# Encoder layer with convolution, differential attention, spatial gating and feed-forward branches

A Trainium2 kernel in Tile, and a series of changes to it. Each change is traced through the code, then its result is given.

The weights listed in `specs` arrive through `load_to` in that order, are split into a rounded `hi` and a remainder `lo`, and their products are built by `mm3` from three matmuls that accumulate in a PSUM bank. The convolution branch writes each gated channel block into `apad`, and `conv` draws its 31 taps a few at a time on the Vector engine beside the attention and gating work. `conv_norm` transposes and normalises the convolved tokens into `ys`, and `conv_silu` transposes them back into `ch` and `cl` for the merge. The branches are summed in `mix`, projected and normalised, and the feed-forward part forms block sums in views of `f` to use seven products in place of eight. Tile dependences order the engines, tensor instructions are kept in program order, and buffers of one tag share their slots in the order of first writes.

## The inputs

The reference program's inputs, by name, type and shape:

~~~text
x: float32 [1, 512, 1024]
norm_mix_pre: float32 [1, 1024]
norm_mix_post: float32 [1, 1024]
w_in: float32 [1, 1024, 10240]
b_gate: float32 [1, 3072]
conv_w: float32 [1, 31, 1024]
conv_b: float32 [1, 1024]
conv_ln_g: float32 [1, 1024]
conv_ln_b: float32 [1, 1024]
lam_q1: float32 [1, 64]
lam_k1: float32 [1, 64]
lam_q2: float32 [1, 64]
lam_k2: float32 [1, 64]
subln_g: float32 [1, 128]
sgu_ln_g: float32 [1, 1024]
sgu_ln_b: float32 [1, 1024]
sgu_w: float32 [1, 8, 128, 128]
sgu_b: float32 [1, 8, 128]
w_proj_conv: float32 [1, 1024, 1024]
w_proj_attn: float32 [1, 1024, 1024]
w_proj_sgu: float32 [1, 1024, 1024]
w_out: float32 [1, 1024, 1024]
norm_ffn_pre: float32 [1, 1024]
norm_ffn_post: float32 [1, 1024]
w_ffn_up: float32 [1, 1024, 4096]
w_ffn_down: float32 [1, 4096, 1024]
~~~

## The kernel

This version passes the check below. Parts that the changes do not touch are left out, as marked.

~~~python
from contextlib import ExitStack
import concourse.bass as bass
import concourse.tile as tile
from concourse import mybir
from concourse.masks import make_identity
from concourse._compat import with_exitstack
F32 = mybir.dt.float32
F32R = mybir.dt.float32r
AF = mybir.ActivationFunctionType
ALU = mybir.AluOpType
AX = mybir.AxisListType
PSUM = bass.MemoryType.PSUM
DRAM = bass.MemoryType.DRAM
P = 128
S = 512
D = 1024
KT = D // P
TT = S // P
H = 8
DFF = 4096
FT = DFF // P
CK = 31
PAD = 15
EPS = 1e-6
LAM_INIT = 0.2
SCALE = 64 ** -0.5
BIG = 2.0 ** 64
LATE = {1: [2], 3: [3], 5: [4], 6: [5], 7: [6, 7]}
AHEAD = 5
CONVG = 11
NORM = 1
TURN = {(2, 2): 0, (3, 2): 1, 1: 2, 2: 3}
W0AT = 1
LOWP = 3000
SHIFT = 112
ZA, ZB, QO, KO, VO, SU, SV, GL = 0, 1024, 2048, 3072, 4096, 5120, 6144, 7168
@with_exitstack
def encoder_layer(ctx: ExitStack, tc: tile.TileContext, a: dict, out: bass.AP):
    nc = tc.nc
    vec, act, pool = nc.vector, nc.scalar, nc.gpsimd
    class pe:
        @staticmethod
        def matmul(*args, **kw):
            return tc.keep_in_program_order(nc.tensor.matmul(*args, **kw))
        @staticmethod
        def transpose(*args, **kw):
            return tc.keep_in_program_order(nc.tensor.transpose(*args, **kw))
    def mk(name, bufs=1, **kw):
        return tc.tile_pool(name=name, bufs=bufs, reuse_waits="tile", **kw)
    def f32(ap):
        return ap.bitcast(F32)
    def split_psum(hi, lo, ps):
        act.activation(hi, ps, AF.Copy)
        return vec.tensor_tensor(lo, ps, f32(hi), op=ALU.subtract)
    x = a["x"]
    wv = {n: a[n].rearrange("(kt p) c -> p kt c", p=P)
          for n in ("w_in", "w_proj_conv", "w_proj_attn", "w_proj_sgu", "w_out", "w_ffn_up", "w_ffn_down")}
    def cols(n, c0):
        return wv[n][:, :, c0:c0 + P]
    def rows(n, k0, c0):
        return wv[n][:, k0:k0 + 2, c0:c0 + 512]
    def rows4(n, k0, c0):
        return wv[n][:, k0:k0 + 4, c0:c0 + 256]
    specs = []
    late = {h: [] for h in range(H)}
    late.update(LATE)
    GLU_LATE = sum(len(l) for l in late.values())
    for c in range(KT - GLU_LATE):
        specs += [cols("w_in", ZB + c * P), cols("w_in", ZA + c * P)]
    def spec_v(pr):
        return [rows4("w_in", k, VO + pr * 256) for k in (0, 4)]
    def spec_qk(h):
        return [cols("w_in", QO + h * P), cols("w_in", KO + h * P)]
    specs += spec_v(0) + spec_qk(0)
    for h in range(H):
        if h + 1 < H:
            specs += spec_qk(h + 1)
        if h % 2 == 0 and h + 2 < H:
            specs += spec_v(h // 2 + 1)
        for c in late[h]:
            specs += [cols("w_in", ZB + c * P), cols("w_in", ZA + c * P)]
    for nh in range(2):
        specs += [rows("w_in", k, SV + nh * 512) for k in range(0, KT, 2)]
    for n in range(KT):
        specs += [cols("w_proj_attn", n * P), cols("w_in", GL + D + n * P)]
    for g in range(KT):
        specs += [cols("w_in", SU + g * P)]
    for n in range(KT):
        specs += [cols("w_proj_sgu", n * P), cols("w_in", GL + 2 * D + n * P)]
    EARLY = 6
    specs += [cols("w_in", GL + n * P) for n in range(EARLY)]
    for n in range(KT):
        specs += [cols("w_in", GL + n * P)] if n >= EARLY else []
        specs += [cols("w_proj_conv", n * P)]
    xp = {"pool": None, "set": range(len(specs) + 4, len(specs) + 9)}
    for nh in range(2):
        specs += [rows("w_out", k, nh * 512) for k in range(0, KT, 2)]
    PLAIN = 4
    for n in range(PLAIN):
        specs += [cols("w_ffn_up", n * P)]
    def pad(stack, name, n):
        stack.enter_context(mk(name)).tile([P, n // 4], F32, tag=name, name=name)
    pad(ctx, "pad0", 384)
    wp = ctx.enter_context(mk("wp"))
    loaded = []
    taken = [0]
    def load_to(n):
        while len(loaded) < min(n, len(specs)):
            if len(loaded) in xp["set"] and xp["pool"] is None:
                break
            src = specs[len(loaded)]
            m = src.shape[2]
            raw = wp.tile([P, 1024], F32, tag="raw", bufs=3, name="w_raw")
            p, n_ = (xp["pool"], 5) if len(loaded) in xp["set"] else (wp, 3)
            hi = p.tile([P, 1024], F32R, tag="hi", bufs=n_, name="w_hi")
            lo = p.tile([P, 1024], F32R, tag="lo", bufs=n_, name="w_lo")
            nc.sync.dma_start(raw.rearrange("p (k c) -> p k c", c=m), src)
            act.activation(hi, raw, AF.Copy)
            vec.tensor_tensor(lo, raw, f32(hi[:, :]), op=ALU.subtract)
            loaded.append((hi.rearrange("p (k c) -> p k c", c=m), lo.rearrange("p (k c) -> p k c", c=m)))
    def take(m=1, ahead=2):
        i = taken[0]
        taken[0] += m
        load_to(i + m + ahead)
        return loaded[i:i + m]
    cp = ctx.enter_context(mk("cp"))
    pad(ctx, "pad1", 448)
    hp = ctx.enter_context(mk("hp"))
    ps = {"pool": None, "a": 4, "b": 4}
    def banks(stack, na):
        ps.update(pool=stack.enter_context(mk(f"ps{na}", space=PSUM)), a=na, b=8 - na)
    def bank(tag):
        return ps["pool"].tile([P, 512], F32, tag=tag, bufs=ps[tag], name=f"ps_{tag}")
    ph = ExitStack()
    banks(ph, 4)
    ident = cp.tile([P, P], F32, tag="ident", name="ident")
    make_identity(nc, ident)
    eps_t = cp.tile([P, 1], F32, tag="eps", name="eps_t")
    pool.memset(eps_t, EPS)
    big = ExitStack()
    cq = big.enter_context(mk("cq"))
    eps_s = cq.tile([P, 1], F32, tag="epss", name="eps_s")
    pool.memset(eps_s, EPS * 2.0 ** -40)
    def bcast(p, tag, src, n):
        t = p.tile([P, n], F32, tag=tag, name=tag)
        pool.dma_start(t, src.partition_broadcast(P))
        return t
    def eps_with(p, ss, scale):
        e = p.tile([P, 1], F32, tag="rs_e", bufs=4, name="rs_e")
        vec.tensor_scalar(e, ss, scale, EPS, op0=ALU.mult, op1=ALU.add)
        return e
    def rstd_of(p, ss, scale, eps=EPS, eps_tile=None, n=1, steps=1):
        v = p.tile([P, n], F32, tag=f"rs_v{n}", bufs=4 if n == 1 else 1, name="rs_v")
        vec.tensor_scalar(v, ss, scale, eps, op0=ALU.mult, op1=ALU.add)
        s = p.tile([P, n], F32, tag=f"rs_s{n}", bufs=4 if n == 1 else 1, name="rs_s")
        act.activation(s, ss, AF.Sqrt, bias=eps_t if eps_tile is None else eps_tile, scale=scale)
        r = p.tile([P, n], F32, tag=f"rs_r{n}", bufs=4 if n == 1 else 1, name="rs_r")
        vec.reciprocal(r, s)
        for _ in range(steps):
            if n == 1:
                vec.scalar_tensor_tensor(s, v, r, r, op0=ALU.mult, op1=ALU.mult)
            else:
                vec.tensor_tensor(s, v, r, op=ALU.mult)
                vec.tensor_tensor(s, s, r, op=ALU.mult)
            vec.tensor_scalar(s, s, -0.5, 1.5, op0=ALU.mult, op1=ALU.add)
            vec.tensor_tensor(r, r, s, op=ALU.mult)
        return r
    def to_T(src, hi, lo, tt):
        for half in range(2):
            b = bank("b")
            for j in range(4):
                kt = half * 4 + j
                pe.transpose(b[:, j * P:(j + 1) * P], src[:, kt * P:(kt + 1) * P], ident)
            b3 = b.rearrange("p (k t) -> p k t", t=P)
            c = slice(half * 4, half * 4 + 4)
            tk = slice(tt * P, (tt + 1) * P)
            ev = act.activation(hi[:, c, tk], b3, AF.Copy)
            vec.tensor_tensor(lo[:, c, tk], b3, f32(hi[:, c, tk]), op=ALU.subtract)
        return ev.ins
    def mm3(o, s, m, first, last):
        pe.matmul(o, s[0], m[0], start=first, stop=False)
        pe.matmul(o, s[0], m[1], start=False, stop=False)
        pe.matmul(o, s[1], m[0], start=False, stop=last)
    def unit_gen(b, w, mov, tk=slice(0, S)):
        for kt in range(KT):
            mm3(b, [t[:, kt] for t in w], [t[:, kt, tk] for t in mov], kt == 0, kt == KT - 1)
            yield
    def run(g):
        for _ in g:
            pass
    def unit(b, w, mov):
        run(unit_gen(b, w, mov))
    def held(name, tag, dt, at=(0, 16)):
        return [hp.tile([P, KT // 2 * S + n], dt, tag=tag + h_, name=name)[:, o:o + KT // 2 * S]
                for h_, n, o in zip("ab", (112, 16), at)]
    class KOf:
        def __init__(self, two):
            self.two = [t.rearrange("p (k s) -> p k s", s=S) for t in two]
        def __getitem__(self, at):
            k = at[1]
            if isinstance(k, slice):
                j = k.start // (KT // 2)
                k = slice(k.start - j * (KT // 2), k.stop - j * (KT // 2))
            else:
                j, k = divmod(k, KT // 2)
            return self.two[j][(at[0], k) + tuple(at[2:])]
    hh = KOf(held("hh", "hh", F32R))
    hl = KOf(held("hl", "hl", F32R))
    with mk("p0") as p0:
        gpre = p0.tile([P, D], F32, tag="gpre", name="gpre")
        act.dma_start(gpre, a["norm_mix_pre"].partition_broadcast(P))
        warm = p0.tile([P, 1], F32, tag="warm", name="warm")
        act.activation(warm, eps_t, AF.Sqrt)
        zero = p0.tile([P, S], F32R, tag="zero", name="zero")
        vec.memset(f32(zero[:, :]), 0.0)
        def keep_warm(n):
            b = bank("b")
            for _ in range(n):
                pe.matmul(b, zero[:, 0:P], zero, start=True, stop=True)
        keep_warm(26)
        xt = []
        for t in range(TT):
            xx = p0.tile([P, D], F32, tag="xx", bufs=4, name="xx")
            nc.sync.dma_start(xx, x[t * P:(t + 1) * P, :])
            xt.append(xx)
            if t == W0AT:
                load_to(1)
        evac = {}
        def norm_x(t):
            sq = p0.tile([P, D], F32, tag="sq", bufs=2, name="sq")
            ss = p0.tile([P, 1], F32, tag="ss", bufs=4, name="ss")
            i = act.activation(sq, xt[t], AF.Square, accum_out=ss)
            if t > 1:
                tc.add_manual_dep(i.ins, evac[t - 2].name, mybir.DependencyInfo(
                    mybir.DependencyClass.NoSync, mybir.DependencyReason.DATA), reason="order")
            r = rstd_of(p0, ss, 1.0 / D)
            hs = p0.tile([P, D], F32, tag="hs", bufs=2, name="hs")
            vec.scalar_tensor_tensor(hs, xt[t], r, gpre, op0=ALU.mult, op1=ALU.mult)
            evac[t] = to_T(hs, hh, hl, t)
# ... lines 240 to 246 left out
        for n, w in enumerate(first):
# ... lines 248 to 252 left out
            else:
                run(unit_gen(fb[n][:, 0:256], w, hT, slice(0, 256)))
            if n < 2:
                norm_x(2 + n)
        for n, w in enumerate(first):
            run(unit_gen(fb[n][:, 256:512], w, hT, slice(256, 512)))
        rowsrc = [("conv_b", 8), ("conv_ln_g", 8), ("conv_ln_b", 8), ("b_gate", 24), ("subln_g", 1), ("sgu_b", 8)]
        prow = p0.tile([P, P], F32, tag="prow", name="prow")
        pool.memset(prow, 0.0)
        off, col = 0, {}
        for n, k in rowsrc:
            pool.dma_start(prow[off:off + k, :], a[n].rearrange("(r c) -> r c", c=P) if len(a[n].shape) == 1 else a[n])
            col[n] = off
            off += k
        cw = p0.tile([32, D], F32, tag="cw", name="cw")
        pool.memset(cw, 0.0)
        pool.dma_start(cw[0:CK, :], a["conv_w"])
        pcol = cq.tile([P, P], F32, tag="pcol", name="pcol")
        b = bank("b")
# ... lines 272 to 275 left out
        convw = cq.tile([P, KT, 32], F32, tag="convw", name="convw")
        vec.tensor_copy(convw, b[:, P:P + KT * 32].rearrange("p (k j) -> p k j", j=32))
        def pc(n, i=0):
            return pcol[:, col[n] + i:col[n] + i + 1]
        sub08 = cq.tile([P, 1], F32, tag="sub08", name="sub08")
        vec.tensor_scalar(sub08, pc("subln_g"), 1.0 - LAM_INIT, None, op0=ALU.mult)
    pad(big, "pad2", 160)
    cvp = big.enter_context(mk("cvp"))
    apad = cvp.tile([P, KT, S + 2 * PAD], F32, tag="apad", name="apad")
    pool.memset(apad[:, :, 0:PAD], 0.0)
    pool.memset(apad[:, :, PAD + S:], 0.0)
    pad(big, "pad3", 64)
    mixp = big.enter_context(mk("mixp"))
    def conv_taps():
        for c in range(KT):
            acc = cvp.tile([P, S], F32, tag="acc", name="acc")
            vec.tensor_scalar(acc, apad[:, c, CK - 1:CK - 1 + S], convw[:, c, CK - 1:CK], pc("conv_b", c),
                              op0=ALU.mult, op1=ALU.add)
            yield
            for j in range(CK - 2, -1, -1):
                o = acc if j else apad[:, c, 0:S]
                vec.scalar_tensor_tensor(o, apad[:, c, j:j + S], convw[:, c, j:j + 1], acc,
                                         op0=ALU.mult, op1=ALU.add)
                yield
    taps = conv_taps()
    def conv(n, behind):
        with tc.issue_after(behind.ins):
            keep = tc.cur_priority
            tc.cur_priority = keep + LOWP
            for _ in range(n):
                next(taps, None)
            tc.cur_priority = keep + (tc.cur_priority - keep - LOWP)
    att = ExitStack()
    ap_ = att.enter_context(mk("att"))
    def glu_gate(bb, p):
        sg = p.tile([P, S], F32, tag="e", bufs=4, name="sg")
        act.activation(sg, bb, AF.Sigmoid)
        return sg
    def glu_out(c, ba, sg):
        conv(CONVG, vec.tensor_tensor(apad[:, c, PAD:PAD + S], ba, sg, op=ALU.mult))
    def glu(c, p):
        wb, wa = take(2)
        bb = bank("a")
        yield from unit_gen(bb, wb, hT)
        sg = glu_gate(bb, p)
        ba = bank("a")
        yield from unit_gen(ba, wa, hT)
        glu_out(c, ba, sg)
    glu_out(0, fb[1], glu_gate(fb[0], ap_))
    sg1 = glu_gate(fb[2], ap_)
    (w,) = take(1)
    b = bank("a")
    unit(b, w, hT)
    glu_out(1, b, sg1)
    for c in range(2, KT - GLU_LATE):
        run(glu(c, ap_))
    lam2 = []
    for i in (1, 2):
        lq = bcast(ap_, f"lq{i}", a[f"lam_q{i}"], 64)
        lk = bcast(ap_, f"lk{i}", a[f"lam_k{i}"], 64)
        pr = ap_.tile([P, 64], F32, tag="lpr", name="lpr")
        sm = cq.tile([P, 1], F32, tag=f"lsm{i}", name="lsm")
        vec.tensor_tensor(pr, lq, lk, op=ALU.mult)
        vec.reduce_sum(sm, pr, axis=AX.X)
        e = cq.tile([P, 1], F32, tag=f"le{i}", name="le")
        act.activation(e, sm, AF.Exp)
        lam2.append(e)
    nlam = cq.tile([P, 1], F32, tag="nlam", name="nlam")
    vec.tensor_tensor(nlam, lam2[1], lam2[0], op=ALU.subtract)
    vec.tensor_scalar(nlam, nlam, -LAM_INIT, None, op0=ALU.add)
    dist = ap_.tile([P, 896], F32, tag="dist", bufs=2, name="dist")
    pool.iota(dist, [[-1, 896]], base=384, channel_multiplier=1, allow_small_or_imprecise_dtypes=True)
    al = ap_.tile([P, 896], F32, tag="dist", bufs=2, name="al")
    vec.scalar_tensor_tensor(al, dist, -1.0, dist, op0=ALU.mult, op1=ALU.max)
    ob = mixp.tile([P, TT, H, P], F32, tag="mix", name="ob")
    oss = cq.tile([P, TT, H], F32, tag="oss", name="oss")
# ... lines 352 to 354 left out
    def proj_qk(h, got):
        wq, wk = take(2)
        bq = bank("a")
        yield from unit_gen(bq, wq, hT)
        qh = ap_.tile([P, 2, S], F32R, tag="qh", bufs=2, name="qh")
        ql = ap_.tile([P, 2, S], F32R, tag="ql", bufs=2, name="ql")
        for j, (s0, s1) in enumerate(((0, 64), (64, 0))):
            src = bq[s0:s0 + 64, :]
            hi, lo = qh[s0:s0 + 64, j], ql[s0:s0 + 64, j]
            act.activation(hi, src, AF.Copy, scale=-SCALE)
            vec.scalar_tensor_tensor(lo, src, -SCALE, f32(hi), op0=ALU.mult, op1=ALU.subtract)
            nc.sync.dma_start(f32(qh[s1:s1 + 64, j]), f32(qh[s0:s0 + 64, j]))
            nc.sync.dma_start(f32(ql[s1:s1 + 64, j]), f32(ql[s0:s0 + 64, j]))
        bk = bank("a")
        yield from unit_gen(bk, wk, hT)
        kk = ap_.tile([P, 2, S], F32R, tag="kk", bufs=2, name="kk")
        for j, (s0, s1) in enumerate(((0, 64), (64, 0))):
            src = bk[s0:s0 + 64, :]
            act.activation(kk[s0:s0 + 64, j], src, AF.Copy)
            vec.tensor_tensor(kk[s1:s1 + 64, j], src, f32(kk[s0:s0 + 64, j]), op=ALU.subtract)
        got["qk", h] = qh, ql, kk
    def proj_v(pr, got):
        w0, w1 = take(2)
        vh = ap_.tile([P, TT, 256], F32R, tag="vh", bufs=2, name="vh")
        vl = ap_.tile([P, TT, 256], F32R, tag="vl", bufs=2, name="vl")
        for t in range(TT):
            b = bank("a")
            tk = slice(t * P, (t + 1) * P)
            for kt in range(KT):
                mm3(b[:, 0:256], (hh[:, kt, tk], hl[:, kt, tk]), [w[:, kt % 4] for w in (w0, w1)[kt // 4]],
                    kt == 0, kt == KT - 1)
                if kt % 2:
                    yield
            split_psum(vh[:, t], vl[:, t], b[:, 0:256])
        got["v", pr] = vh, vl
    state = {"al": al}
    def head(h, got):
        qh, ql, kk = got["qk", h]
        nal = ap_.tile([P, 896], F32, tag="dist", bufs=2, name="al")
        act.activation(nal, state["al"], AF.Copy, scale=0.5)
        state["al"] = nal
        ath = ap_.tile([P, TT, S], F32R, tag="ath", bufs=1, name="ath")
        atl = ap_.tile([P, TT, S], F32R, tag="atl", bufs=1, name="atl")
        ats = {}
        def scores(q):
            tk = slice(q * P, (q + 1) * P)
            ex = []
            for j in range(2):
# ... lines 403 to 405 left out
                m = ap_.tile([P, 1], F32, tag="m", bufs=6, name="m")
                vec.tensor_tensor_reduce(b, b, nal[:, 384 - q * P:896 - q * P], 1.0, 3.0e38,
                                         ALU.add, ALU.min, m)
                e = ap_.tile([P, S], F32, tag="e", bufs=4, name="e")
                l = ap_.tile([P, 1], F32, tag="l", bufs=6, name="l")
                act.activation(e, b, AF.Exp, bias=m, scale=-1.0, accum_out=l)
                r = ap_.tile([P, 1], F32, tag="r", bufs=6, name="r")
                vec.reciprocal(r, l)
                ex.append((e, r))
            c1 = ap_.tile([P, 1], F32, tag="c1", bufs=4, name="c1")
            vec.tensor_tensor(c1, ex[1][1], nlam, op=ALU.mult)
            at = ap_.tile([P, S], F32, tag="at", bufs=4, name="at")
# ... lines 418 to 420 left out
        def turn(q):
            tk = slice(q * P, (q + 1) * P)
            b = bank("b")
            for kt in range(TT):
                pe.transpose(b[:, kt * P:(kt + 1) * P], ats[q][:, kt * P:(kt + 1) * P], ident)
            split_psum(ath[:, :, tk], atl[:, :, tk], b.rearrange("p (k t) -> p k t", t=P))
# ... lines 427 to 435 left out
        oT = ap_.tile([P, S], F32, tag="oT", bufs=2, name="oT")
# ... lines 437 to 441 left out
        junk = ap_.tile([P, P], F32, tag="junk", bufs=2, name="junk")
# ... lines 443 to 445 left out
    def chain(*gens):
        for g in gens:
            yield from g
# ... lines 449 to 465 left out
    STEPS = 9
    def go(n):
        for _ in range(n):
            next(fill, None)
# ... lines 470 to 486 left out
    gv = [sp.tile([P, D], F32, tag="gv", bufs=4, name="gv") for _ in range(TT)]
    def sv_half(nh, ws, tag):
        bs = [bank(tag) for _ in range(TT)]
        for i, w in enumerate(ws):
            for t in range(TT):
                tk = slice(t * P, (t + 1) * P)
                for k in range(2):
                    kt = 2 * i + k
                    mm3(bs[t], (hh[:, kt, tk], hl[:, kt, tk]), [x_[:, k] for x_ in w], kt == 0, kt == KT - 1)
                yield
        for t in range(TT):
            act.activation(gv[t][:, nh * 512:(nh + 1) * 512], bs[t], AF.Gelu)
# ... lines 499 to 501 left out
    fin = cq.tile([P, TT * H], F32, tag="fin", name="fin")
    vec.tensor_scalar(fin, oss2, 2.0 ** 88, 2.0 ** -20, op0=ALU.is_lt, op1=ALU.mult)
    vec.tensor_tensor(orr, orr, fin, op=ALU.mult)
    bh = brp.tile([P, KT, S], F32R, tag="bh", name="bh")
    bl = brp.tile([P, KT, S], F32R, tag="bl", name="bl")
# ... lines 507 to 517 left out
    gvh = sp.tile([P, TT, D], F32R, tag="gvh", name="gvh")
    gvl = sp.tile([P, TT, D], F32R, tag="gvl", name="gvl")
    def ln_stats(p, parts):
        st = p.tile([P, 2, 6], F32, tag="st", bufs=4, name="st")
        for i, s in enumerate(parts):
            vec.bn_stats(st[:, i], s)
        mv = p.tile([P, 2], F32, tag="mv", bufs=4, name="mv")
        vec.bn_aggr(mv, st)
        r = rstd_of(p, mv[:, 1:2], 1.0)
        nb = p.tile([P, 1], F32, tag="nb", bufs=4, name="nb")
        vec.scalar_tensor_tensor(nb, mv[:, 0:1], -1.0, r, op0=ALU.mult, op1=ALU.mult)
        return mv, r, nb
    def gv_norm(t):
        mv, r, nb = ln_stats(sp, [gv[t][:, 0:512], gv[t][:, 512:1024]])
        act.activation(gv[t], gv[t], AF.Identity, bias=nb, scale=r)
        vec.tensor_tensor(gv[t], gv[t], sg_g, op=ALU.mult)
        vec.tensor_tensor(gv[t], gv[t], sg_b, op=ALU.add)
        act.activation(gvh[:, t], gv[t], AF.Copy)
        vec.tensor_tensor(gvl[:, t], gv[t], f32(gvh[:, t]), op=ALU.subtract)
    mix = mixp.tile([P, KT, S], F32, tag="mix", name="mix")
    def gate(p, wg, bri, n, tag="g", bufs=3):
        bg = bank("a")
        unit(bg, wg, hT)
        g = p.tile([P, S], F32, tag=tag, bufs=bufs, name="g")
        act.activation(g, bg, AF.Sigmoid, bias=pc("b_gate", bri * KT + n))
        return g
    def merge(p, name, mov, bri, first=False, last=None, hook=None, early=()):
        for n in range(KT):
            if n < len(early):
                (wpj,), g = take(1), early[n]
            else:
# ... lines 549 to 557 left out
            else:
                vec.tensor_tensor(g, bp, g, op=ALU.mult)
                done = vec.tensor_tensor(mix[:, n], mix[:, n], g, op=ALU.add)
            if hook:
                hook(n, done)
            if last:
                act.activation(last[0][:, n], mix[:, n], AF.Copy)
                vec.tensor_tensor(last[1][:, n], mix[:, n], f32(last[0][:, n]), op=ALU.subtract)
    ws_t = {}
    def beside_attn(n, i):
        if n < TT:
            gv_norm(n)
            conv(5, i)
        else:
            conv(14, i)
        if n == TT:
            wraw = sp.tile([P, D], F32, tag="gv", bufs=4, name="wraw")
            pool.dma_start(wraw.rearrange("p (g s) -> p g s", s=P), a["sgu_w"].rearrange("g t s -> t g s"))
            ws_t["raw"] = wraw
        if n == 6:
            turn_ws()
    def turn_ws():
        wraw = ws_t["raw"]
        wsh = sp.tile([P, KT, P], F32R, tag="gv", bufs=4, name="wsh")
        wsl = sp.tile([P, KT, P], F32R, tag="gv", bufs=4, name="wsl")
        for half in range(2):
            b = bank("b")
            for j in range(4):
                g = half * 4 + j
                pe.transpose(b[:, j * P:(j + 1) * P], wraw[:, g * P:(g + 1) * P], ident)
            split_psum(wsh[:, half * 4:half * 4 + 4], wsl[:, half * 4:half * 4 + 4],
                       b.rearrange("p (k t) -> p k t", t=P))
        ws_t["s"] = wsh, wsl
    merge(sp, "w_proj_attn", (bh, bl), 1, first=True, hook=beside_attn)
    wsh, wsl = ws_t["s"]
    sh = brp.tile([P, KT, S], F32R, tag="bh", name="sh")
    sl = brp.tile([P, KT, S], F32R, tag="bl", name="sl")
    for g in range(KT):
# ... lines 596 to 599 left out
        mx = sp.tile([P, S], F32, tag="g", bufs=3, name="mx")
        act.activation(mx, b, AF.Identity, bias=pc("sgu_b", g))
        bu = bank("a")
        unit(bu, w, hT)
        gu = sp.tile([P, S], F32, tag="g", bufs=3, name="gu")
# ... lines 605 to 608 left out
        vec.tensor_tensor(gu, b2, gu, op=ALU.mult)
        act.activation(sh[:, g], gu, AF.Copy)
        conv(3, vec.tensor_tensor(sl[:, g], gu, f32(sh[:, g]), op=ALU.subtract))
    sgs.close()
    c3 = ExitStack()
    p3 = c3.enter_context(mk("p3"))
    ch = p3.tile([P, KT, S], F32R, tag="ch", name="ch")
    cl = p3.tile([P, KT, S], F32R, tag="cl", name="cl")
    ys = []
    def conv_norm(t):
        bs = [bank("b") for _ in range(2)]
        for c in range(KT):
            pe.transpose(bs[c // 4][:, (c % 4) * P:(c % 4 + 1) * P], apad[:, c, t * P:(t + 1) * P], ident)
        mv, r, nb = ln_stats(p3, bs)
        y = p3.tile([P, D], F32, tag="y", bufs=4, name="y")
        for i in range(2):
            act.activation(y[:, i * 512:(i + 1) * 512], bs[i], AF.Identity, bias=nb, scale=r)
        ys.append(y)
    def conv_silu(c):
        b = bank("b")
        for t in range(TT):
            pe.transpose(b[:, t * P:(t + 1) * P], ys[t][:, c * P:(c + 1) * P], ident)
        f = p3.tile([P, S], F32, tag="g", bufs=3, name="f")
        act.activation(f, b, AF.Silu, bias=pc("conv_ln_b", c), scale=pc("conv_ln_g", c))
        act.activation(ch[:, c], f, AF.Copy)
        vec.tensor_tensor(cl[:, c], f, f32(ch[:, c]), op=ALU.subtract)
    merge(p3, "w_proj_sgu", (sh, sl), 2, hook=lambda n, i: conv(9 if n < KT - 1 else KT * CK, i))
    ga = []
    for n in range(EARLY):
        (wg,) = take(1)
        ga.append(gate(p3, wg, 0, n, "ga", EARLY))
        if NORM <= n < NORM + 2:
            conv_norm(2 * (n - NORM))
# ... lines 642 to 645 left out
    mh = brp.tile([P, KT, S], F32R, tag="bh", name="mh")
    ml = brp.tile([P, KT, S], F32R, tag="bl", name="ml")
    merge(p3, "w_proj_conv", (ch, cl), 0, last=(mh, ml), early=ga)
    c3.close()
    dp = ctx.enter_context(mk("dp", space=DRAM))
    x1d = dp.tile([S, D], F32, name="x1d")
    h2h = KOf(held("h2h", "hh", F32R, (SHIFT, 0)))
    h2l = KOf(held("h2l", "hl", F32R, (SHIFT, 0)))
    with mk("p4") as p4:
        xp["pool"] = p4
        gpost = bcast(p4, "gpost", a["norm_mix_post"], D)
        gpre2 = bcast(p4, "gpre2", a["norm_ffn_pre"], D)
        xr = mixp.tile([P, TT, D], F32, tag="mix", name="xr")
        pool.dma_start(xr, x.rearrange("(t p) c -> p t c", p=P))
        wk = cvp.tile([P, TT, D], F32, tag="apad", name="wk")
        ws = take(4)
        b0 = [bank("a") for _ in range(TT)]
        b1 = [bank("b") for _ in range(TT)]
        def out_mm(bs, t, i, w):
            tk = slice(t * P, (t + 1) * P)
            for k in range(2):
                kt = 2 * i + k
                mm3(bs[t], (mh[:, kt, tk], ml[:, kt, tk]), [x_[:, k] for x_ in w], kt == 0, kt == KT - 1)
# ... lines 669 to 673 left out
        for t in range(TT):
# ... lines 675 to 678 left out
            ss = p4.tile([P, 2], F32, tag="ss", bufs=4, name="ss")
            u, jk = wk[:, t], p4.tile([P, D], F32, tag="jk", bufs=3, name="jk")
# ... lines 681 to 684 left out
            for i, bs in enumerate((b0, b1)):
                hf = slice(i * 512, (i + 1) * 512)
                vec.tensor_tensor(u[:, hf], bs[t], gpost[:, hf], op=ALU.mult)
            vec.scalar_tensor_tensor(u, u, r, xr[:, t], op0=ALU.mult, op1=ALU.add)
            nc.sync.dma_start(x1d[t * P:(t + 1) * P, :], u)
            s2 = p4.tile([P, 1], F32, tag="s2", bufs=4, name="s2")
            act.activation(jk, u, AF.Square, accum_out=s2)
            r2 = rstd_of(p4, s2, 1.0 / D)
            vec.scalar_tensor_tensor(jk, u, r2, gpre2, op0=ALU.mult, op1=ALU.mult)
            h2s.append(jk)
        early = take(4)
        eb = [bank("a") for _ in early]
        h2 = (h2h, h2l)
        for n, w in enumerate(early):
            run(unit_gen(eb[n][:, 0:256], w, h2, slice(0, 256)))
            if n in TURN:
                to_T(h2s[TURN[n]], h2h, h2l, TURN[n])
# ... lines 702 to 704 left out
    f = fp.tile([P, FT, S], F32, tag="f", name="f")
    blocks = {}
    def load_block(q, name):
        if q < FT // 4:
            i, j = int(name[0]) - 1, int(name[1]) - 1
            p, tag, n_ = (wp, "raw", 3) if name == "12" else (fp, "aq", 6)
            t = p.tile([P, 1024], F32, tag=tag, bufs=n_, name="w_raw")
            nc.sync.dma_start(t.rearrange("p (k c) -> p k c", c=256),
                              rows4("w_ffn_up", 4 * j, q * 512 + i * 256))
            blocks[q, name] = t
    def snap(src, t=None):
        if t is None:
            t = fp.tile([P, S], F32, tag="sn", bufs=4, name="snap")
        order(act.activation(t, src, AF.Copy))
        return t
    for n in ("11", "21", "22", "12"):
        load_block(1, n)
    fp.tile([P, S], F32, tag="sn", bufs=4, name="snap")
    fp.tile([P, S], F32, tag="r", bufs=2, name="r")
    ring = fp.tile([P, 8 * 1024 + P], F32R, tag="ring", name="ring")
    pin = [True]
    def order(i):
        return tc.keep_in_program_order(i) if pin[0] else i
    def half(j, at):
        return ring[:, at + j * 1024:at + (j + 1) * 1024]
    def f_out(n, ts, src, sign):
        order(act.activation(src, src, AF.Relu, scale=sign))
        order(act.activation(f[:, n:n + 2, ts], src.rearrange("p (x t) -> p x t", x=2), AF.Square))
    def plain(n):
        b = eb[n]
        run(unit_gen(b[:, 256:512], early[n], h2, slice(256, 512)))
    def plain_out(n):
        r = fp.tile([P, S], F32, tag="r", bufs=2, name="r")
        order(act.activation(r, eb[n], AF.Relu))
        order(act.activation(f[:, n], r, AF.Square))
    t1, t2 = slice(0, 256), slice(256, 512)
    def quarter(j, ts):
        return [t[:, 4 * j:4 * j + 4, ts] for t in h2]
    sums = []
    for i in range(8):
        sums.append(f[:, 16 + 2 * i:18 + 2 * i].rearrange("p n s -> p (n s)"))
    def q4(t):
        return t.rearrange("p (k s) -> p k s", s=256)
    B = {}
    for i, (j, k) in enumerate(((0, 0), (0, 1), (1, 1), (1, 0))):
        h_, l_ = quarter(j, (t1, t2)[k])
        B[j, k] = sums[i]
    T = {}
    def block(j, k):
        h_, l_ = quarter(j, (t1, t2)[k])
        order(vec.tensor_tensor(q4(B[j, k]), f32(h_), f32(l_), op=ALU.add))
    def side(i):
        if i in (0, 3):
            m, n = ((0, 0), (0, 1)) if i == 0 else ((1, 1), (0, 1))
            order(vec.tensor_tensor(sums[4 + i], B[m], B[n], op=ALU.subtract))
        else:
            order(vec.scalar_tensor_tensor(sums[4 + i], sums[3 + i], -1.0, B[1, 2 - i], op0=ALU.mult,
                                           op1=ALU.subtract))
    def side_hi(i):
        T[i] = q4(half(2 * i, SHIFT)), q4(half(2 * i + 1, SHIFT))
        order(act.activation(half(2 * i, SHIFT), sums[4 + i], AF.Copy))
    def side_lo(i):
        order(vec.tensor_tensor(half(2 * i + 1, SHIFT), sums[4 + i], f32(half(2 * i, SHIFT)), op=ALU.subtract))
    def w_sum(q, i):
        g = lambda n: blocks[q, n]
        if i == 2:
            blocks[q, "x"] = wp.tile([P, 1024], F32, tag="raw", bufs=3, name="w_sum")
            order(vec.tensor_tensor(g("x"), g("21"), g("22"), op=ALU.add))
        elif i in (3, 4):
            order(vec.tensor_tensor(g("x"), g("x"), g("11" if i == 3 else "12"), op=ALU.add))
        elif i == 6:
            order(vec.tensor_tensor(g("21"), g("21"), g("11"), op=ALU.add))
    def w_hi(q, i):
        hi = wp.tile([P, 1024], F32R, tag="hi", bufs=3, name="w_hi")
        lo = wp.tile([P, 1024], F32R, tag="lo", bufs=3, name="w_lo")
        blocks[q, i] = hi, lo, blocks[q, ("11", "12", "x", "x", "x", "22", "21")[i]]
        order(act.activation(hi, blocks[q, i][2], AF.Copy))
    def w_lo(q, i):
        hi, lo, raw = blocks[q, i]
        order(vec.tensor_tensor(lo, raw, f32(hi[:, :]), op=ALU.subtract))
        blocks[q, i] = [t.rearrange("p (k c) -> p k c", c=256) for t in (hi, lo)]
    def operand(q, i):
        w_sum(q, i)
        w_hi(q, i)
        w_lo(q, i)
    def product(o, q, i, m, first):
        w = blocks.pop((q, i))
        for kt in range(4):
            for x_ in range(2):
                xc, oc = slice(x_ * P, (x_ + 1) * P), slice(x_ * 256, (x_ + 1) * 256)
                for p_, (sw, sm) in enumerate(((0, 0), (0, 1), (1, 0))):
                    pe.matmul(o[:, oc], w[sw][:, kt, xc], m[sm][:, kt], start=first and kt + x_ + p_ == 0,
                              stop=kt == 3 and p_ == 2, skip_group_check=True)
    def plus(ps_, t):
        r = fp.tile([P, S], F32, tag="r", bufs=2, name="r")
        order(vec.tensor_tensor(r, ps_, t, op=ALU.add))
        return r
    ORDER = ("p1", "p5", "p6", "p2", "p7", "p4", "p3")
    seq = [("p1", i) for i in range(4)] + [(1, 0), (1, 1)]
    units = iter(range(2, 8))
    for p_ in ("p5", "p6", "p2", "p7"):
        for i in range(4):
            seq.append((p_, i))
            if i % 2 and p_ != "p2":
                seq.append((1, next(units)))
    units = iter(range(5))
    for p_ in ("p4", "p3"):
        for i in range(4):
            seq.append((p_, i))
            if i % 2:
                seq.append((2, next(units)))
    seq += [(2, 4), (2, 5), (2, 6), (2, 7)]
    A_OF = {"p1": (1, 1), "p2": (1, 2), "p3": (1, 2), "p4": (2, 2), "p5": (2, 1), "p6": (2, 1), "p7": (1, 1)}
    B_OF = {"p1": [], "p2": [(2, 1)], "p3": [(2, 2)], "p4": [(2, 1)], "p5": [], "p6": [], "p7": []}
    def fa(j, k, p_):
        n0 = 8 * (k - 1) + 4 * p_
        return f[:, n0:n0 + 4, (j - 1) * 256:j * 256]
    def w_raws(step):
        p_, i = step
        if p_ in B_OF:
            return [rows("w_ffn_down", 8 * (k - 1) + 2 * i, (n - 1) * 512) for k, n in B_OF[p_]]
        return [rows("w_ffn_down", 16 + 2 * i, (p_ - 1) * 512)]
    todo = [r for st in seq for r in w_raws(st)]
    raws = []
    def top_up():
        while todo and len(raws) < 3:
            t = wp.tile([P, 1024], F32, tag="raw", bufs=3, name="w_raw")
            nc.sync.dma_start(t.rearrange("p (k c) -> p k c", c=512), todo.pop(0))
            raws.append(t)
    sums2 = {}
    def sum_at(n, i):
        return sums2[n, i // 2][:, (i % 2) * 1024:(i % 2 + 1) * 1024]
    def load_sum(n, i):
        if i % 2 == 0:
            sums2[n, i // 2] = hp.tile([P, KT // 2 * S + (16 if i else 112)], F32,
                                       tag=("hh" if n == "t1" else "hl") + "ab"[i // 2], name=n)
        nc.sync.dma_start(sum_at(n, i).rearrange("p (k c) -> p k c", c=512),
                          rows("w_ffn_down", *((2 * i, 0) if n == "t1" else (8 + 2 * i, 512))))
    def add_sum(n, i):
        pool.dma_start(sum_at(n, i).rearrange("p (k c) -> p k c", c=512), rows("w_ffn_down", 2 * i, 512),
                       accum_op=ALU.add)
# ... lines 846 to 874 left out
    def w_prep(step):
# ... lines 876 to 884 left out
        hi = wp.tile([P, 1024], F32R, tag="hi", bufs=3, name="w_hi")
        lo = wp.tile([P, 1024], F32R, tag="lo", bufs=3, name="w_lo")
# ... lines 887 to 890 left out
    def prep(n):
        if n == 0:
            f_prep(seq[0])
        if n + 1 < len(seq):
            f_prep(seq[n + 1])
        if n < len(seq):
            w_prep(seq[n])
        if n < len(seq) and seq[n][0] in ("p1", "p6"):
            add_sum("t1" if seq[n][0] == "p1" else "t3", seq[n][1])
# ... lines 900 to 948 left out
    for q in range(1, FT // 4):
        c1, c2 = 4 * q, 4 * q + 2
        def ahead(i):
            if i + 2 < 7:
                if q > 1:
                    operand(q, i + 2)
            elif q + 1 < FT // 4:
                operand(q + 1, i + 2 - 7)
            else:
                prep(i - 5)
        def behind(i):
            if q == 1:
                first(i)
# ... lines 962 to 989 left out
        if q == FT // 4 - 1:
# ... lines 991 to 994 left out
            plain_f += [fp.tile([P, 1024], F32R, tag="aq", bufs=6, name="f_part") for _ in range(4)]
# ... lines 996 to 1005 left out
    ss = cp.tile([P, TT, 2], F32, tag="fss", name="fss")
# ... lines 1007 to 1011 left out
    BANKS = {"p1": bd, "p2": bd, "p5": be, "p3": be, "p6": ba, "p7": ba, "p4": bc, 1: bd + bc, 2: be + ba}
# ... lines 1013 to 1029 left out
    def finish(nh, t, xs=None):
        hf = slice(nh * 512, (nh + 1) * 512)
        src = BANKS[nh + 1][t]
        jk = fp.tile([P, S], F32, tag="r", bufs=2, name="jk")
# ... lines 1034 to 1047 left out
    TAIL = 3
    s1 = e_ = v6 = w7 = None
    for n, step in enumerate(seq[:-TAIL]):
# ... lines 1051 to 1060 left out
        elif step == ("p6", 3):
            v6 = fp.tile([P, 2, S], F32, tag="aq", bufs=6, name="v6")
# ... lines 1063 to 1066 left out
        elif step == ("p7", 3):
            w7 = fp.tile([P, 2, S], F32, tag="aq", bufs=6, name="w7")
# ... lines 1069 to 1092 left out
_INS = ["x", "norm_mix_pre", "norm_mix_post", "w_in", "b_gate", "conv_w", "conv_b", "conv_ln_g", "conv_ln_b",
# ... lines 1094 to 1096 left out
def build(arrays):
    import concourse.bacc as _bacc
    nc = _bacc.Bacc("TRN2", target_bir_lowering=False, num_devices=1)
    args = {}
    for n in _INS:
        a = arrays[f"in_{n}_dram"]
        args[n] = nc.dram_tensor(f"in_{n}_dram", a.shape, mybir.dt.from_np(a.dtype), kind="ExternalInput").ap()
    out = nc.dram_tensor("out_0_dram", (S, D), F32, kind="ExternalOutput").ap()
    with tile.TileContext(nc) as tc:
        encoder_layer(tc, args, out)
    return nc
def kernel(**inputs):
    import numpy as np
    from concourse.bass_utils import run_bass_kernel_spmd
    arrays = {f"in_{n}_dram": np.ascontiguousarray(np.asarray(inputs[n])[0]) for n in _INS}
    nc = build(arrays)
    r = run_bass_kernel_spmd(nc, [arrays], core_ids=[0])
    return r.results[0]["out_0_dram"].reshape(1, S, D)
~~~

## The check

Each version is built for the chip and then run in the instruction-level simulator with its race detector on. The run must end, and the outputs must be finite and agree with the reference within bounds. A version can fail by a data race (a PSUM bank conflict among them), a semaphore race, a deadlock, NaN or inf, wrong values, a read of memory that it has not written, or a refusal by the build. The simulator fills memory that was never written with NaN and refuses most reads of bytes that still belong to an earlier tile. Tile gives a tile its slot at its first write; tiles of one tag take their slots in the order in which the code first writes them, while other ready work may be reordered; a deadlock over slots is found when the kernel is built.

## Change 1, to the kernel above

~~~diff
--- before.py
+++ after.py
@@ -620,10 +620,11 @@
         for c in range(KT):
             pe.transpose(bs[c // 4][:, (c % 4) * P:(c % 4 + 1) * P], apad[:, c, t * P:(t + 1) * P], ident)
         mv, r, nb = ln_stats(p3, bs)
-        y = p3.tile([P, D], F32, tag="y", bufs=4, name="y")
+        if not ys:
+            ys.extend(brp.tile([P, TT, D], F32, tag="bh", name="y")[:, t_] for t_ in range(TT))
+        y = ys[t]
         for i in range(2):
             act.activation(y[:, i * 512:(i + 1) * 512], bs[i], AF.Identity, bias=nb, scale=r)
-        ys.append(y)
     def conv_silu(c):
         b = bank("b")
         for t in range(TT):
~~~

The change replaces the four `y` tiles of `p3` in `conv_norm` with views that a generator takes from `brp.tile` calls of tag "bh" on the first call, kept in `ys`. Two things are to be checked: whether all views in `ys` can hold their data together until `conv_silu` has read them, and whether their use of tag "bh" falls between the last read of `sh` and the first write of `mh`.

The call `brp.tile([P, TT, D], F32, tag="bh", name="y")` stands in the element of the generator expression, so it is evaluated once per `t_`. `ys` therefore holds one view from each of four tiles, each 4 × 1024 × 4 bytes = 16 KiB per partition. `mk` sets `bufs=1` by default and no printed request of tag "bh" raises it, so the four tiles share one slot. `conv_norm(0)` writes `ys[0]`, and its tile takes the slot.

The tile is freed after its last reader. Eight `conv_silu` calls fill the eight chunks of `ch`, and each transposes `ys[0]` to `ys[3]` in turn, in program order through `pe.transpose`. In the first call the transpose of `ys[1]` stands ahead of seven later reads of `ys[0]`. That transpose waits for the activation that writes `ys[1]`, the activation waits for the slot, and the slot waits for those seven reads. The circle is closed.

The text does place `ys` after `merge(p3, "w_proj_sgu", (sh, sl), 2` and before `mh`, but `mh` never gets its turn for the slot.

Verdict: it deadlocks.

Result: the version deadlocked.

~~~text
DeadlockException: Deadlock detected!
Tile xr_6231 (needed by I-6232, InstDMACopy from kernel.py::660) is waiting for a slot of tag 'mix' of pool 'mixp' (bufs=1); all of that tag's slots are held by mix_3782.
Tile y_5575 (needed by I-5606, InstActivation from kernel.py::627) is waiting for a slot of tag 'bh' of pool 'brp' (bufs=1); all of that tag's slots are held by y_5574.
Tile ps_b_5669 (needed by I-5671, InstMatmult from kernel.py::47) is waiting for a slot of tag 'b' of pool 'ps4' (bufs=4); all of that tag's slots are held by ps_b_5580, ps_b_5581, ps_b_5641, ps_b_5642.
Tile w_hi_5767 (needed by I-5770, InstActivation from kernel.py::118) is waiting for a slot of tag 'hi' of pool 'wp' (bufs=3); all of that tag's slots are held by w_hi_5516, w_hi_5609, w_hi_5698.
[cut]
~~~

## Change 2, to the kernel above

~~~diff
--- before.py
+++ after.py
@@ -286,17 +286,29 @@
     pool.memset(apad[:, :, PAD + S:], 0.0)
     pad(big, "pad3", 64)
     mixp = big.enter_context(mk("mixp"))
+    POOLED = (1, 3, 5, 7)
+    def tile_taps(c):
+        acc = cvp.tile([P, S], F32, tag="acc", name="acc")
+        vec.tensor_scalar(acc, apad[:, c, CK - 1:CK - 1 + S], convw[:, c, CK - 1:CK], pc("conv_b", c),
+                          op0=ALU.mult, op1=ALU.add)
+        yield
+        for j in range(CK - 2, -1, -1):
+            o = acc if j else apad[:, c, 0:S]
+            vec.scalar_tensor_tensor(o, apad[:, c, j:j + S], convw[:, c, j:j + 1], acc,
+                                     op0=ALU.mult, op1=ALU.add)
+            yield
+    def pool_taps(c):
+        acc = cvp.tile([P, S], F32, tag="pacc", name="acc")
+        pool.tensor_scalar(acc, apad[:, c, CK - 1:CK - 1 + S], convw[:, c, CK - 1:CK], pc("conv_b", c),
+                           op0=ALU.mult, op1=ALU.add)
+        for j in range(CK - 2, -1, -1):
+            pr = cvp.tile([P, S], F32, tag="ppr", name="pr")
+            pool.tensor_scalar(pr, apad[:, c, j:j + S], convw[:, c, j:j + 1], None, op0=ALU.mult)
+            pool.tensor_tensor(acc if j else apad[:, c, 0:S], acc, pr, op=ALU.add)
     def conv_taps():
         for c in range(KT):
-            acc = cvp.tile([P, S], F32, tag="acc", name="acc")
-            vec.tensor_scalar(acc, apad[:, c, CK - 1:CK - 1 + S], convw[:, c, CK - 1:CK], pc("conv_b", c),
-                              op0=ALU.mult, op1=ALU.add)
-            yield
-            for j in range(CK - 2, -1, -1):
-                o = acc if j else apad[:, c, 0:S]
-                vec.scalar_tensor_tensor(o, apad[:, c, j:j + S], convw[:, c, j:j + 1], acc,
-                                         op0=ALU.mult, op1=ALU.add)
-                yield
+            if c not in POOLED:
+                yield from tile_taps(c)
     taps = conv_taps()
     def conv(n, behind):
         with tc.issue_after(behind.ins):
@@ -312,7 +324,10 @@
         act.activation(sg, bb, AF.Sigmoid)
         return sg
     def glu_out(c, ba, sg):
-        conv(CONVG, vec.tensor_tensor(apad[:, c, PAD:PAD + S], ba, sg, op=ALU.mult))
+        i = vec.tensor_tensor(apad[:, c, PAD:PAD + S], ba, sg, op=ALU.mult)
+        if c in POOLED:
+            pool_taps(c)
+        conv(CONVG, i)
     def glu(c, p):
         wb, wa = take(2)
         bb = bank("a")
@@ -620,10 +635,12 @@
         for c in range(KT):
             pe.transpose(bs[c // 4][:, (c % 4) * P:(c % 4 + 1) * P], apad[:, c, t * P:(t + 1) * P], ident)
         mv, r, nb = ln_stats(p3, bs)
-        y = p3.tile([P, D], F32, tag="y", bufs=4, name="y")
+        if not ys:
+            yt = brp.tile([P, TT, D], F32, tag="bh", name="y")
+            ys.extend(yt[:, t_] for t_ in range(TT))
+        y = ys[t]
         for i in range(2):
             act.activation(y[:, i * 512:(i + 1) * 512], bs[i], AF.Identity, bias=nb, scale=r)
-        ys.append(y)
     def conv_silu(c):
         b = bank("b")
         for t in range(TT):
~~~

The change computes the convolution of the `POOLED` channels on the GpSimd engine through `pool_taps`, leaves the others to `tile_taps`, and places the `conv_norm` outputs in `yt` of tag "bh". Two things are to be checked: whether every tap that `conv` draws reads an `apad` channel that `glu_out` has already written, and whether `yt` occupies its slot only between the last read of `sh` and the first write of `mh`.

`conv_taps` walks channels 0, 2, 4 and 6 with `CK` = 31 yields each, 124 in all. `glu_out(c)` writes its channel before it draws `CONVG` = 11, so 11(c + 1) taps are out after it, and `specs` keeps the late channels in the order 2 to 7. Channel 2 starts at tap 32, drawn in `glu_out(2)`; channel 4 at tap 63, in `glu_out(5)`; channel 6 at tap 94, past the 88 of all eight calls. The last merge hook draws `KT * CK`, more than all 124, so the generator is empty after it. `pool_taps(c)` follows the product of its own channel, runs 1 + 30 taps and reads no column past the 542 of `apad`. Each `pr` is read before the next one takes its slot.

`yt` is one tile of 16 KiB per partition, as `sh` is. Its first write in `conv_norm(0)` follows the merge that takes `(sh, sl)`. `mh` is first written from `mix` in the merge that takes `(ch, cl)`, and all eight `conv_silu` calls that produce those have then read `ys`. The slot passes on without a circle.

Verdict: it passes the check.

Result: the version passed the check.

## Change 3, on top of change 2

~~~diff
--- before.py
+++ after.py
@@ -287,9 +287,9 @@
     pad(big, "pad3", 64)
     mixp = big.enter_context(mk("mixp"))
     POOLED = (1, 3, 5, 7)
-    def tile_taps(c):
-        acc = cvp.tile([P, S], F32, tag="acc", name="acc")
-        vec.tensor_scalar(acc, apad[:, c, CK - 1:CK - 1 + S], convw[:, c, CK - 1:CK], pc("conv_b", c),
+    def tile_taps(c, eng, tag):
+        acc = cvp.tile([P, S], F32, tag=tag, name="acc")
+        eng.tensor_scalar(acc, apad[:, c, CK - 1:CK - 1 + S], convw[:, c, CK - 1:CK], pc("conv_b", c),
                           op0=ALU.mult, op1=ALU.add)
         yield
         for j in range(CK - 2, -1, -1):
@@ -308,7 +308,7 @@
     def conv_taps():
         for c in range(KT):
             if c not in POOLED:
-                yield from tile_taps(c)
+                yield from tile_taps(c, vec, "acc")
     taps = conv_taps()
     def conv(n, behind):
         with tc.issue_after(behind.ins):
@@ -326,7 +326,7 @@
     def glu_out(c, ba, sg):
         i = vec.tensor_tensor(apad[:, c, PAD:PAD + S], ba, sg, op=ALU.mult)
         if c in POOLED:
-            pool_taps(c)
+            run(tile_taps(c, pool, "pacc"))
         conv(CONVG, i)
     def glu(c, p):
         wb, wa = take(2)
@@ -636,8 +636,7 @@
             pe.transpose(bs[c // 4][:, (c % 4) * P:(c % 4 + 1) * P], apad[:, c, t * P:(t + 1) * P], ident)
         mv, r, nb = ln_stats(p3, bs)
         if not ys:
-            yt = brp.tile([P, TT, D], F32, tag="bh", name="y")
-            ys.extend(yt[:, t_] for t_ in range(TT))
+            ys.extend(brp.tile([P, TT, D], F32, tag="bh", name="y")[:, t_] for t_ in range(TT))
         y = ys[t]
         for i in range(2):
             act.activation(y[:, i * 512:(i + 1) * 512], bs[i], AF.Identity, bias=nb, scale=r)
~~~

The change gives `tile_taps` an engine and a tag, runs the `POOLED` channels through it on `pool`, and fills `ys` from `brp.tile` calls inside a generator. Two things are to be checked: whether `scalar_tensor_tensor` with these operands is an instruction the GpSimd engine accepts, and whether all views in `ys` can hold their data together in tag "bh" until `conv_silu` has read them.

`tile_taps(c, eng, tag)` uses `eng` in one instruction, the seed `eng.tensor_scalar`; the loop below it still reads `vec.scalar_tensor_tensor`. `run(tile_taps(c, pool, "pacc"))` therefore issues one GpSimd instruction and 30 Vector taps. The seed reads `apad`, `convw` and `pc("conv_b", c)`, and the first Vector tap waits for `acc` as for any write from another engine. No `scalar_tensor_tensor` reaches GpSimd, so the first place holds.

`brp.tile(...)` is the element of the generator in `ys.extend`, so it runs for each `t_` and makes four tiles of tag "bh". `mk` sets `bufs=1` by default and no printed "bh" request raises it: one slot. `conv_norm(0)` writes `ys[0]` and takes the slot until its last reader is done.

Eight `conv_silu` calls, one for each chunk of `ch`, transpose `ys[0]` to `ys[3]`, kept in program order by `pe`. The first call's transpose of `ys[1]` stands ahead of seven later reads of `ys[0]`. It waits for the write of `ys[1]`, that write waits for the slot, and the slot waits for those seven reads. Nothing in this circle can move.

Verdict: it deadlocks.

Result: the version deadlocked.

~~~text
DeadlockException: Deadlock detected!
Tile xr_6231 (needed by I-6232, InstDMACopy from kernel.py::675) is waiting for a slot of tag 'mix' of pool 'mixp' (bufs=1); all of that tag's slots are held by mix_3910.
Tile y_5575 (needed by I-5606, InstActivation from kernel.py::642) is waiting for a slot of tag 'bh' of pool 'brp' (bufs=1); all of that tag's slots are held by y_5574.
Tile ps_b_5669 (needed by I-5671, InstMatmult from kernel.py::47) is waiting for a slot of tag 'b' of pool 'ps4' (bufs=4); all of that tag's slots are held by ps_b_5580, ps_b_5581, ps_b_5641, ps_b_5642.
Tile w_hi_5767 (needed by I-5770, InstActivation from kernel.py::118) is waiting for a slot of tag 'hi' of pool 'wp' (bufs=3); all of that tag's slots are held by w_hi_5516, w_hi_5609, w_hi_5698.
[cut]
~~~

## Change 4, to the kernel above

~~~diff
--- before.py
+++ after.py
@@ -752,7 +752,10 @@
     T = {}
     def block(j, k):
         h_, l_ = quarter(j, (t1, t2)[k])
-        order(vec.tensor_tensor(q4(B[j, k]), f32(h_), f32(l_), op=ALU.add))
+        if k == 0:
+            pool.tensor_tensor(q4(B[j, k]), f32(h_), f32(l_), op=ALU.add)
+        else:
+            order(vec.tensor_tensor(q4(B[j, k]), f32(h_), f32(l_), op=ALU.add))
     def side(i):
         if i in (0, 3):
             m, n = ((0, 0), (0, 1)) if i == 0 else ((1, 1), (0, 1))
~~~

The change issues the additions of `block` with `k == 0` on the GpSimd engine without `order`, and leaves those with `k == 1` on the Vector engine under `order`. Two things are to be checked: whether every reader of `B[0, 0]` and `B[1, 0]`, `side` included, waits for the GpSimd write, and whether the unpinned instructions can be scheduled among the pinned ones without a cycle over slots.

`B` maps `(0, 0)`, `(0, 1)`, `(1, 1)`, `(1, 0)` to `sums[0]` to `sums[3]`, so GpSimd writes `sums[0]` and `sums[3]`, planes 16–17 and 22–23 of `f`. `side(0)` reads `B[0, 0]`; `side(2)` reads `B[1, 2 - i]`, which is `B[1, 0]`. The dependence comes from the tracked accesses to `f`, not from `order`, so both Vector reads get a wait on the GpSimd addition. Operands are `[P, 4, 256]` on each side. `f` takes 64 KiB per partition and `h2h`, `h2l` come from `hp`, so all lie in SBUF; the Trainium skill's GPSIMD Engine Reference rules out PSUM, which none of them uses.

The addition competes with no other tile for a slot, because its output is a view of `f`, the one printed tile of tag "f". It waits for the `to_T` writes of tokens 0 to 255, which do not pass through `order`. Each `load_sum` tile takes its tag, "hha" to "hlb", after every reader of the half of `h2h` or `h2l` that held that tag, the additions that read it included, so `add_sum` stands behind them on GpSimd. The edges run from `to_T` to the addition, then to `side` and `load_sum`; none leads back.

Verdict: it passes the check.

Result: the version passed the check.
